# A change to a kernel

A Trainium2 kernel in raw Bass. Each change is traced through the code before it is run; then its result is given, and at the end why.

## The inputs

From the reference program:

~~~python
D_MODEL = 1024
BATCH = 1
SEQ = 512
DEPTH = 1
D_MIX = D_MODEL
ATT_HEADS = 8
ATT_KV_HEADS = 2
ATT_HEAD_DIM = 64
ATT_GROUP = ATT_HEADS // ATT_KV_HEADS
WINDOW = 128
ATT_BLOCK = WINDOW
ROPE_THETA = 10000.0
MLSTM_HEADS = 4
MLSTM_V_DIM = D_MIX // 2 // MLSTM_HEADS
MLSTM_QK_DIM = MLSTM_V_DIM // 2
MLSTM_CHUNK = 64
CONV_WIDTH = 4
F_BIAS_LO = 3.0
F_BIAS_HI = 6.0
PEER_HEADS = 8
PEER_KEYS = 128
PEER_EXPERTS = PEER_KEYS * PEER_KEYS
PEER_QUERY_DIM = 256
PEER_HALF = PEER_QUERY_DIM // 2
PEER_TOPK = 16
PEER_BLOCK = 64
N_MOD = 6
NORM_EPS = 1e-6
ATT_WIDTH = ATT_HEADS * ATT_HEAD_DIM
ATT_KV_WIDTH = ATT_KV_HEADS * ATT_HEAD_DIM
MLSTM_QK_WIDTH = MLSTM_HEADS * MLSTM_QK_DIM
MLSTM_WIDTH = MLSTM_HEADS * MLSTM_V_DIM
IN_SIZES = (ATT_WIDTH, ATT_KV_WIDTH, ATT_KV_WIDTH, MLSTM_QK_WIDTH, MLSTM_QK_WIDTH, MLSTM_WIDTH, MLSTM_HEADS, MLSTM_HEADS, MLSTM_WIDTH)
IN_SPLITS = tuple(int(s) for s in np.cumsum(IN_SIZES)[:-1])
D_IN = int(sum(IN_SIZES))
~~~

The reference program's inputs, by name, type and shape:

~~~text
x: float32 [1, 512, 1024]
c: float32 [1, 1024]
positions: int32 [1, 512]
w_mod: float32 [1, 1024, 6144]
b_mod: float32 [1, 6144]
g_pre_mix: float32 [1, 1024]
g_post_mix: float32 [1, 1024]
w_in: float32 [1, 1024, 2312]
conv_w: float32 [1, 4, 512]
b_igate: float32 [1, 4]
b_fgate: float32 [1, 4]
mlstm_norm_g: float32 [1, 4, 128]
att_sinks: float32 [1, 8]
w_out: float32 [1, 1024, 1024]
g_pre_ffn: float32 [1, 1024]
g_post_ffn: float32 [1, 1024]
peer_wq: float32 [1, 1024, 2048]
peer_keys1: float32 [1, 8, 128, 128]
peer_keys2: float32 [1, 8, 128, 128]
peer_u: float32 [1, 16384, 1024]
peer_v: float32 [1, 16384, 1024]
~~~

## The kernel

This version passes the check below. Parts that the changes do not touch are left out, as marked.

~~~python
from contextlib import ExitStack
import concourse.bass as bass
from concourse import mybir
F32 = mybir.dt.float32
F32R = mybir.dt.float32r
I32 = mybir.dt.int32
U32 = mybir.dt.uint32
ALU = mybir.AluOpType
ACT = mybir.ActivationFunctionType
AX = mybir.AxisListType.X
P = 128
T = 512
NT = T // P
D = 1024
DC = D // P
# ... lines 16 to 20 left out
EPS = 1e-6
# ... lines 22 to 27 left out
PH, PK, PTOP = 8, 128, 16
NE = PK * PK
NBLK = NE // P
CAND = [(a, b) for a in range(PTOP) for b in range(PTOP) if (a + 1) * (b + 1) <= PTOP]
NCAND = len(CAND)
K = PH * PTOP
NA, NB = P, 64
T0 = NA + NB
TD = T - T0
KB = K * NB // P
# ... lines 38 to 42 left out
NBG = NBLK // BG
NHOT = 4
RING = 4
PE_BLOCK, PE_STEP = 4.8, 0.92
LEAD = 56
SEL_AT = {0: 12, 1: 26, 2: 32, 3: 39}
G_END = LEAD - 6
LESS = 40
DVE_BEHIND = 11.0
ROWS_LEAD, ROWS_TAIL = (14, 26), 62
NF = NBLK - LEAD
# ... lines 54 to 59 stand in the diff
EIDX_B_AT = RG
LATE = 2
def tile_of(m):
    return 1 if m < STEPS_OF[1] else 2 if m < STEPS_OF[1] + STEPS_OF[2] else 3
def spread(n, turns):
    at = [i * n // len(turns) for i in range(len(turns) + 1)]
    return {t: at[i + 1] - at[i] for i, t in enumerate(turns)}
def gate_steps():
    steps, m = [[] for _ in range(LEAD)], 0
    ends = {1: SEL_AT[2], 2: SEL_AT[3], 3: G_END}
    for t in (1, 2, 3):
# ... lines 71 to 74 left out
def rows_by_turn():
# ... lines 76 to 78 left out
    n |= spread(NROWS - sum(ROWS_LEAD) - ROWS_TAIL, range(LEAD, NBLK))
    n |= spread(ROWS_TAIL, range(NBLK, END - 1))
    return n
STEPS, ROWS_AT = gate_steps(), rows_by_turn()
TURN_OF = [turn for turn in range(END) for _ in range(ROWS_AT[turn])]
class Chain:
# ... lines 85 to 89 left out
    def wait(self):
        self.eng.wait_ge(self.sem, self.n)
    def __call__(self, ins):
        self.put(ins)
        self.wait()
class Banks:
    def __init__(self, psum, order, full, free):
        self.psum, self.full, self.free, self.n = psum, full, free, len(full)
        self.number = {name: i for i, name in enumerate(order)}
        assert len(self.number) == len(order)
# ... lines 100 to 115 left out
def rsqrt(nc, step, y, a, half_a, t):
    step(nc.vector.tensor_scalar(t.bitcast(U32), a.bitcast(U32), 1, None, ALU.logical_shift_right))
    step(nc.vector.tensor_scalar(y.bitcast(I32), t.bitcast(I32), -1.0, float(0x5F3759DF), ALU.mult, ALU.add))
    step(nc.vector.tensor_scalar(half_a, a, -0.5, None, ALU.mult))
    for _ in range(3):
        step(nc.vector.tensor_tensor(t, y, y, ALU.mult))
        step(nc.vector.tensor_tensor(t, t, half_a, ALU.mult))
        step(nc.vector.scalar_tensor_tensor(out=y, in0=t, scalar=1.5, in1=y, op0=ALU.add, op1=ALU.mult))
def mix_block(nc, A, keep):
    x_sb, hT, ident, cols, gg2 = keep["x"], keep["hT"], keep["ident"], keep["cols"], keep["gg2"]
    with ExitStack() as ctx:
# ... lines 127 to 132 left out
        mod_no = {m: i for i, m in enumerate(mods)}
# ... lines 134 to 137 left out
        slab_no = {s: i for i, s in enumerate(slabs)}
# ... lines 139 to 171 left out
        g_post = sb("g_post", [P, D])
        gg1 = sb("gg1", [P, D])
        m_norm = sb("m_norm", [P, MH * MV])
        stat = sb("stat", [P, 5, 16])
# ... lines 176 to 186 left out
        both = sb("both", [P, NT, D])
        q_rot = both[:, :, 0:512]
        wide = both[:, :, 512:1024]
# ... lines 190 to 199 left out
        x_halves = x_sb[:].rearrange("p t (i n) -> p (t i) n", i=2)
# ... lines 201 to 216 left out
        names = ("rows_in bc_in small_in dve_chain act_chain pool_chain consts xn_ready mods_made beside_in angles trig_done "
                 "hT_ready f_abs f_exp f_ln gates_done diag_done em_done conv_pad conv_done silu_e mqk_ready "
                 "g_post2_in decay_done qrot_done krot_done v_done att_max att_exp att_normed mh_done o_gate_done mix_sq xn2_ready").split()
        S = {n: sem(n) for n in names}
        block = ctx.enter_context(nc.Block())
        def slab_of(name):
            if name[0] == "mod" and EARLY <= mod_no[name] < BESIDE:
                return x_sb[:].rearrange("p t (i n) -> p (t i) n", i=2)
# ... lines 225 to 235 left out
        def x_new(t):
            return late[:, t * D:(t + 1) * D]
        @block.sync
        def _(sp):
            for t in range(NT):
                sp.dma_start(x_sb[:, t, :], A["x"][0, t * P:(t + 1) * P, :]).then_inc(x_in[t], 16)
            sp.dma_start(rows[0:48, :], A["b_mod"][0].rearrange("(r p) -> r p", p=P)).then_inc(S["rows_in"], 16)
            sp.dma_start(rows[48:56, :], A["g_pre_mix"][0].rearrange("(r p) -> r p", p=P)).then_inc(S["rows_in"], 16)
            sp.dma_start(rows[56:64, :], A["g_pre_ffn"][0].rearrange("(r p) -> r p", p=P)).then_inc(S["rows_in"], 16)
            sp.dma_start(rows[64:80, :], A["conv_w"][0].rearrange("j (r p) -> (j r) p", p=P)).then_inc(S["rows_in"], 16)
            sp.dma_start(rows[80:88, :], A["c"][0].rearrange("(r p) -> r p", p=P)).then_inc(S["rows_in"], 16)
            for n, name in enumerate(slabs):
                if n >= NW:
                    old = slabs[n - NW]
                    if old[0] != "mod":
                        bk.wait_full(sp, *last_use[old])
                    else:
                        sp.wait_ge(S["mods_made"], mod_no[old] + 1)
                if name[0] == "mod":
                    src, c0, w = A["w_mod"], name[1] * D + name[2] * 512, 512
# ... lines 256 to 260 left out
                sp.dma_start(slab_of(name)[:, :, 0:w],
                             src[0, :, c0:c0 + w].rearrange("(c p) n -> p c n", p=P)).then_inc(slab_in[n % NW], 16)
            sp.wait_ge(S["decay_done"], MH * NT)
            for t in range(NT):
                sp.dma_start(x_sb[:, t, :], A["x"][0, t * P:(t + 1) * P, :]).then_inc(x_in[t], 16)
# ... lines 266 to 300 left out
        def _(pe):
            mm, tr = nc.tensor.matmul, nc.tensor.transpose
# ... lines 303 to 404 left out
            def att_values(n):
# ... lines 406 to 416 left out
                pe.wait_ge(S["v_done"], NT)
# ... lines 418 to 510 left out
        def _(act):
# ... lines 512 to 547 left out
            def att_exp(n):
                act.wait_ge(S["att_max"], n + 1)
                keys = P if n == 0 else 2 * P
                for h in range(HEADS):
                    func(sc[:, n % 2, h, 0:keys], sc[:, n % 2, h, 0:keys], ACT.Exp, bias=mx[:, n % 2, 1, h:h + 1],
                         accum_out=mx[:, n % 2, 3, h:h + 1])
# ... lines 554 to 602 left out
            def mix_squares(t):
                for h in range(2):
                    bk.wait_full(act, "out", h, t)
                    func(sc[:, 0, 0:2, :], bk("out", h, t).rearrange("p (a b) -> p a b", a=2), ACT.Square,
                         accum_out=stat[:, 0, 2 * t + h:2 * t + h + 1]).then_inc(S["mix_sq"], 1)
# ... lines 608 to 624 left out
        def _(dve):
# ... lines 626 to 636 left out
            for t in range(NT):
                v.tensor_scalar(both[:, t, :], x_sb[:, t, :], stat[:, 1, t:t + 1], None, ALU.mult).then_inc(S["xn_ready"], 1)
# ... lines 639 to 678 left out
            for h in range(2):
# ... lines 680 to 684 left out
                for c in range(4 * h, 4 * h + 4):
                    bk.wait_released(dve, "xT", c)
                    v.tensor_scalar(hT[:, c, :], hT[:, c, :], cols[:, 8 * SCALE1 + c:8 * SCALE1 + c + 1],
                                    cols[:, 8 * SHIFT1 + c:8 * SHIFT1 + c + 1], ALU.mult, ALU.add).then_inc(S["hT_ready"], 1)
# ... lines 689 to 751 left out
            for t in range(NT):
# ... lines 753 to 758 left out
                v.tensor_copy(v_att[:, t, :, :, :], bk("kv", t)[:, P:2 * P].rearrange("p (g d) -> p g d", g=KV).unsqueeze(2)
                              .broadcast_to([P, KV, 2, DH])).then_inc(S["v_done"], 1)
# ... lines 761 to 763 left out
                v.tensor_tensor(dst, dst, tmp, ALU.add).then_inc(S["krot_done"], 1)
# ... lines 765 to 901 left out
            for t in range(NT):
                dve.wait_ge(S["mix_sq"], 2 * t + 2)
                step(v.tensor_tensor(stat[:, 0, 8 + t:9 + t], stat[:, 0, 2 * t:2 * t + 1], stat[:, 0, 2 * t + 1:2 * t + 2], ALU.add))
                mean_to_rstd(D, 1, 8 + t)
                for h in range(2):
                    at = slice(h * 512, h * 512 + 512)
                    ins = v.scalar_tensor_tensor(out=x_new(t)[:, at], in0=bk("out", h, t), scalar=stat[:, 1, 8 + t:9 + t],
# ... lines 909 to 913 left out
                step(v.tensor_tensor(x_sb[:, t, :], x_sb[:, t, :], x_new(t), ALU.add))
                step(v.tensor_tensor_reduce(out=x_new(t), in0=x_sb[:, t, :], in1=x_sb[:, t, :], scale=1.0, scalar=0.0,
                                            op0=ALU.mult, op1=ALU.add, accum_out=stat[:, 0, 12 + t:13 + t]))
                mean_to_rstd(D, 1, 12 + t)
                v.tensor_scalar(x_new(t), x_sb[:, t, :], stat[:, 1, 12 + t:13 + t], None, ALU.mult).then_inc(S["xn2_ready"], 1)
            bk.wait_full(dve, "h2T", 3, 1)
            for c in range(4, DC):
                ins = v.tensor_scalar(hT[:, c, 3 * P:T], bk("h2T", 3, 1)[:, (c - 4) * P:(c - 3) * P],
                                      cols[:, SCALE2 * 8 + c:SCALE2 * 8 + c + 1], cols[:, SHIFT2 * 8 + c:SHIFT2 * 8 + c + 1],
                                      ALU.mult, ALU.add)
            bk.release(ins, "h2T", 3, 1)
def largest(v, step, rows):
    for values, indices, src, spare in rows:
        step.put(v.max(values[:, 0:8], src))
    step.wait()
# ... lines 929 to 932 left out
    step.wait()
    for values, indices, src, spare in rows:
        step.put(v.max(values[:, 8:16], spare))
    step.wait()
    for values, indices, src, spare in rows:
        step.put(v.max_index(indices[:, 8:16], values[:, 8:16], spare))
    step.wait()
RECTS = [(0, 1, 0, 8), (1, 1, 0, 4), (2, 2, 0, 2), (4, 4, 0, 1),
         (0, 1, 8, 8), (1, 1, 4, 4), (2, 1, 2, 3), (3, 1, 2, 2), (4, 1, 1, 2), (5, 3, 1, 1), (8, 8, 0, 1)]
FIRST = sum(nr * nb for r, nr, b0, nb in RECTS[:4])
def query_block(nc, A, keep, s_all):
    hT, ident, hH, hL, h_rows = keep["hT"], keep["ident"], keep["hH"], keep["hL"], keep["h_rows"]
    val, idx = keep["val"], keep["idx"]
    with ExitStack() as ctx:
# ... lines 947 to 950 left out
        M = 2 * PH
# ... lines 952 to 969 left out
        def _(sp):
            for s in range(M // 2):
                if s == 1:
                    for half, name in enumerate(("peer_keys1", "peer_keys2")):
                        sp.dma_start(keys[:].rearrange("p (h two) d -> p h two d", two=2)[:, :, half, :],
                                     A[name][0].rearrange("h k d -> k h d")).then_inc(keys_in, 16)
                if s >= 2:
                    sp.wait_ge(wq_lo, s - 1)
                sp.dma_start(wq[:, s % 2, :, :], A["peer_wq"][0, :, s * 2 * P:(s + 1) * 2 * P]
                             .rearrange("(c p) n -> p c n", p=P)).then_inc(wq_in[s % 2], 16)
            for n in range(RING):
                sp.dma_start(keep["ring"][:, n, :], A["peer_u"][0, n * P:(n + 1) * P, :]).then_inc(keep["u_in"][n], 16)
        @block.scalar
        def _(act):
# ... lines 984 to 995 left out
            for i in range(2):
                bk.wait_full(act, "hb", i)
                bk.release(func(keep["h_rows_b"][0:NB, i * 512:(i + 1) * 512], bk("hb", i)[0:NB, :], ACT.Copy), "hb", i)
# ... lines 999 to 1031 left out
        def _(pe):
            mm, tr = nc.tensor.matmul, nc.tensor.transpose
# ... lines 1034 to 1037 left out
            for i in range(2):
                for k in range(4):
                    last = tr(bk("hb", i)[0:NB, k * P:(k + 1) * P], hT[:, 4 * i + k, NA:NA + NB], ident[:])
                bk.done(last, "hb", i)
            def query(m):
# ... lines 1043 to 1046 left out
                for c in range(DC):
                    if m == 0:
                        pe.wait_ge(h_lo, c // 2 + 1)
                    for h in (hH, hL):
                        mm(bk("q", m), wqH[:, s % 2, c, at], h[:, c, :], start=(c == 0 and h is hH), stop=False)
                pe.wait_ge(wq_lo, s + 1)
                for c in range(DC):
                    last = mm(bk("q", m), wqL[:, s % 2, c, at], hH[:, c, :], start=False, stop=(c == DC - 1))
# ... lines 1055 to 1062 left out
            for m in range(M):
# ... lines 1064 to 1068 left out
                for t in range(NT):
                    last = mm(bk("s", m)[:, t * P:(t + 1) * P], qT[:, m % 2, t * P:(t + 1) * P], keysT[:, m, :],
                              start=True, stop=True)
                bk.done(last, "s", m)
def peer_block(nc, A, keep, s_all, S_dram, G_dram, out):
    x_sb, gg2, ident, hH, hL, h_rows = (keep[n] for n in ("x", "gg2", "ident", "hH", "hL", "h_rows"))
    val, idx, ub = keep["val"], keep["idx"], keep["ring"]
    with ExitStack() as ctx:
# ... lines 1077 to 1082 left out
        M = 2 * PH
        pool_a = s_all[:].rearrange("p m t k -> p (m t k)")
        vb = pool_a[:, 0:4 * D].rearrange("p (q d) -> p q d", q=RING)
        onehot = pool_a[:, 0:NHOT * GT * 2 * P].rearrange("p (b k i n) -> p b k i n", b=NHOT, k=GT, i=2)
        y0 = pool_a[:, 4 * D:6 * D].rearrange("p (i d) -> p i d", i=2)
        hit_of = lambda nh, n: pool_a[:, 4 * D:4 * D + nh * 8 * n].rearrange("p (a k n) -> p a k n", a=nh, k=8)
        work = pool_a[:, 4 * D + 32 * NCAND:4 * D + (32 + PH) * NCAND].rearrange("p (a n) -> p a n", a=PH)
        act_out = pool_a[:, 6 * D:6 * D + 2 * TD].rearrange("p (b t) -> p b t", b=2)
        a = pool_a[:, 6 * D + 2 * TD:6 * D + 4 * TD].rearrange("p (b t) -> p b t", b=2)
        fold = pool_a[:, 6 * D + 4 * TD + 4 * P:6 * D + 4 * TD + 4 * P + 3 * NB]
        stage = sb("stage", [P, 2, NBLK, TB])
        gbuf = stage[:].rearrange("p g i t -> p g (i t)").rearrange("p g (q b t) -> p g q b t", q=NTB, b=BG)
        more_rows = sb("more_rows", [P, RG - 4, D])
        H = sb("hi_slots", [P, 2, D], F32R)
        L = sb("lo_slots", [P, 2, D], F32R)
# ... lines 1098 to 1100 left out
        both = spare[:, 0:M * NCAND].rearrange("p (x n) -> p x n", x=M)
        cv, ci = both[:, 0:PH, :], both[:, PH:M, :]
        posf, chosen = (spare[:, 2 * PH * NCAND + i * K:2 * PH * NCAND + (i + 1) * K].rearrange("p (h k) -> p h k", h=PH) for i in range(2))
        dots = sb("dots", [P, K + KB])
        coef = sb("coef", [P, K + KB])
        eidx = sb("eidx", [P, K + KB], U32)
        gate_b = sb("gate_b", [P, KB])
        top = sb("top", [P, NT, PH, PTOP])
        pos = sb("top_pos", [P, PH, PTOP], U32)
        chosen_u = sb("chosen_u", [P, 2, K], U32)
        tsum = sb("tsum", [P, 2, NT, PH])
        sel = sb("sel", [P, NT - 1, 2, K])
# ... lines 1113 to 1115 left out
        minus_one = sb("minus_one", [P, P], F32R)
        stat = sb("y_stat", [P, 5, 8])
        y = ub
        yc, sq = vb[:, 1, :], vb[:, 0, 0:512]
        ps = ctx.enter_context(nc.psum_tensor("peer_psum", [P, 8, 512], F32))
        uT_of = lambda b: ps[:, 2 * b:2 * b + 2, :].rearrange("p a n -> p (a n)")
        y_bank = lambda g, h: ps[:, 2 * g + h, :]
        rows_in, s_stored, g_stored, g_in = sems("rows_in", RG), sems("s_stored", 2), sems("g_stored", 2), sems("g_in", 2)
        u_in, v_in, s_loaded, out_done = keep["u_in"], sems("v_in", RING), sems("s_loaded", RING), sems("out_done", NT)
        (iota_ready, consts, chain, top_ready, gate_exp, sel_ready, selT_full, selT_done, hot_dve, g_full,
         g_staged, eidx_ready, eidx_b_in, hb_in, row_done, dots_gelu, coef_ready) = (sem(n) for n in (
# ... lines 1127 to 1136 stand in the diff
        def y_of(t, h):
            return y0[:, 0, h * 512:(h + 1) * 512] if t == 0 else ps[:, 6 + h, :] if t == 1 else y_bank(t - 2, h)
        def slot_of(w):
            return 1 if w < NF - 1 else (w - NF + 1) % 2
        def wait_slot(eng, w):
            if w == 0:
                eng.wait_ge(u_done, LEAD)
            elif w < NF - 1:
                eng.wait_ge(v_done, w)
            elif w == NF - 1:
                eng.wait_ge(u_done, NBLK)
            else:
                eng.wait_ge(v_done, w - 1)
        block = ctx.enter_context(nc.Block())
        @block.sync
        def _(sp):
            def load_u(n):
                sp.dma_start(ub[:, n % RING, :], A["peer_u"][0, n * P:(n + 1) * P, :]).then_inc(u_in[n % RING], 16)
            def load_v(w):
                sp.dma_start(vb[:, w % RING, :], A["peer_v"][0, ORDER[w] * P:(ORDER[w] + 1) * P, :]).then_inc(v_in[w % RING], 16)
            def load_g(i):
                sp.dma_start(gbuf[:, i % 2, :, :, :].rearrange("p q b t -> p (q b t)"),
                             G_dram[ORDER[BG * i] // BG].rearrange("p q n -> p (q n)")).then_inc(g_in[i % 2], 16)
            sp.dma_start(keep["h_rows_b"][NB:P, :], keep["h_rows_b"][0:NB, :]).then_inc(hb_in, 16)
            for it in range(LEAD):
                sp.wait_ge(u_turned, it + 1)
                load_u(it + RING)
                sp.wait_ge(s_ready, it + 1)
                sp.dma_start(S_dram[it], act_out[:, it % 2, :]).then_inc(s_stored[it % 2], 16)
                for m in STEPS[it]:
                    if m % (TB // GT) == TB // GT - 1:
                        q = m // (TB // GT)
                        sp.wait_ge(g_staged, m + 1)
                        sp.dma_start(G_dram[:, :, q:q + 1, :].rearrange("g p a n -> p g (a n)"),
                                     stage[:, q % 2, :, :].rearrange("p (g i) t -> p g (i t)", g=NBG)).then_inc(g_stored[q % 2], 16)
                if it == G_END + 2:
                    for i in range(2):
                        sp.wait_ge(g_stored[i], 16 * (NTB // 2))
                    load_g(0)
                    sp.wait_ge(g_full, GSTEPS)
# ... lines 1177 to 1179 left out
            for i in range(2):
                sp.wait_ge(s_stored[i], 16 * (LEAD // 2))
            for n in range(LEAD, END):
                if n + RING < NBLK:
                    sp.wait_ge(u_turned, n + 1)
                    load_u(n + RING)
                w = n - LEAD - 1
                if 0 <= w and w + RING < NBLK:
                    sp.wait_ge(a_ready, w + 1)
                    if w + RING >= NF:
                        sp.dma_start(s_in[:, w % RING, :], S_dram[ORDER[w + RING]]).then_inc(s_loaded[w % RING], 16)
                    if w % BG == BG - 1 and w // BG + 2 < NBG:
# ... lines 1192 to 1199 stand in the diff
        @block.gpsimd
        def _(pool):
            nc.gpsimd.iota(iota_i[:], pattern=[[1, P]], base=0, channel_multiplier=0).then_inc(iota_ready, 1)
            pool.wait_ge(eidx_ready, 1)
            for j in range(NROWS):
                if j == EIDX_B_AT:
                    pool.wait_ge(eidx_ready, 2)
                    pool.dma_start(eidx[NB:P, K:K + KB], chosen_u[0:NB, 0, KB:K]).then_inc(eidx_b_in, 16)
                if j == K:
                    pool.wait_ge(eidx_b_in, 16)
                if j == K + 1:
                    pool.wait_ge(sel_ready, 2)
                    pool.dma_start(gate_b[NB:P, :], top[0:NB, 1, :, :].rearrange("p h k -> p (h k)")[:, KB:K]).then_inc(eidx_b_in, 16)
                if j >= RG:
                    pool.wait_ge(row_done, j - RG + 1)
                table, k = ("peer_u", j) if j < K + KB else ("peer_v", j - K - KB)
# ... lines 1216 to 1218 left out
        def _(act):
            func = nc.scalar.activation
            def lead_high(n):
                act.wait_ge(u_turned, n + 1)
                if n >= 2:
                    act.wait_ge(u_done, n - 1)
                func(H[:, n % 2, :], uT_of(n % 2), ACT.Copy).then_inc(u_high, 1)
            def lead_low(n):
                act.wait_ge(u_less, n + 1)
                func(L[:, n % 2, :], uT_of(n % 2), ACT.Copy).then_inc(u_low, 1)
            def gelu(n, bank):
                act.wait_ge(u_done, n + 1)
                if 2 <= n < LEAD + 2:
                    act.wait_ge(s_stored[n % 2], 16 * (n // 2))
                elif n >= LEAD + 2:
                    act.wait_ge(a_ready, n - 1 - LEAD)
                func(act_out[:, n % 2, :], ps[:, bank, 0:TD], ACT.Gelu).then_inc(s_ready, 1)
# ... lines 1236 to 1241 left out
            def value_high(w):
                act.wait_ge(v_in[w % RING], 16 * (w // RING + 1))
                wait_slot(act, w)
                func(H[:, slot_of(w), :], vb[:, w % RING, :], ACT.Copy).then_inc(v_hi, 1)
# ... lines 1246 to 1260 left out
            for n in range(LEAD, END):
                w = n - LEAD - 1
                if LEAD < n <= NBLK:
                    gelu(n - 1, 6 + (n - 1) % 2)
                if n < NBLK:
                    act.wait_ge(half_turned, n - LEAD + 1)
                    act.wait_ge(u_done, n)
                    func(H[:, 0, 0:512], ps[:, 6 + n % 2, :], ACT.Copy).then_inc(ua_high, 1)
                if 0 <= w < NBLK and n >= NBLK:
                    value_high(w)
                if 0 <= w < NBLK:
                    act.wait_ge(a_ready, w + 1)
                    if w >= 2:
                        act.wait_ge(v_done, w - 1)
                    func(aHL[:, w % 2, :, 0], a[:, w % 2, :], ACT.Copy).then_inc(a_hi, 1)
                if n < NBLK:
                    act.wait_ge(u_turned, n + 1)
                    func(H[:, 0, 512:D], ps[:, 7 - n % 2, :], ACT.Copy).then_inc(ub_high, 1)
                if 0 <= w < NBLK and n < NBLK:
                    value_high(w)
                for i, last in enumerate((K, K + KB)):
# ... lines 1282 to 1293 stand in the diff
                    func(sq[:], y_of(t, h), ACT.Square, accum_out=stat[:, 0, 2 * i + h:2 * i + h + 1]).then_inc(y_sq, 1)
                    act.wait_ge(y_sq, 2 * i + h + 1)
        @block.tensor
        def _(pe):
            mm, tr = nc.tensor.matmul, nc.tensor.transpose
            def wait_low(n):
                if n < LESS:
                    pe.wait_ge(u_low, n + 1)
                else:
                    pe.wait_ge(u_low_late, n - LESS + 1)
            def lead_turn(n):
                b = n % 2
# ... lines 1306 to 1308 left out
                for c in range(DC):
                    last = mm(uT_of(b)[:, c * P:(c + 1) * P], ub[:, n % RING, c * P:(c + 1) * P], ident[:], is_transpose=True,
                              start=(c % 4 == 0), stop=(c % 4 == 3), skip_group_check=True)
                last.then_inc(u_turned, 1)
            def lead_less(n):
                pe.wait_ge(u_high, n + 1)
                for i in range(2):
                    last = mm(ps[:, 2 * (n % 2) + i, :], minus_one[:], H[:, n % 2, i * 512:(i + 1) * 512],
                              start=False, stop=True, skip_group_check=True)
                last.then_inc(u_less, 1)
            def scores_high(bank, b):
                for c in range(DC):
                    for h in (hH, hL):
                        mm(ps[:, bank, 0:TD], H[:, b, c * P:(c + 1) * P], h[:, c, T0:T], start=(c == 0 and h is hH), stop=False)
            def scores_low(bank, b):
                for c in range(DC):
                    last = mm(ps[:, bank, 0:TD], L[:, b, c * P:(c + 1) * P], hH[:, c, T0:T], start=False, stop=(c == DC - 1))
                last.then_inc(u_done, 1)
            def gates(m):
# ... lines 1328 to 1330 left out
                for k in range(GT):
                    last = mm(ps[:, 6 + m % 2, :].rearrange("p (i t) -> p t i", t=GT)[:, k, :], onehot[:, m % NHOT, k, 0, :],
                              onehot[:, m % NHOT, k, 1, :], start=True, stop=True)
                last.then_inc(g_full, 1)
            def turn_choice(t):
                pe.wait_ge(sel_ready, t + 1)
                pe.wait_ge(g_staged, sum(STEPS_OF[k] for k in range(1, t)))
# ... lines 1338 to 1344 left out
            for it in range(LEAD):
                if it + 1 < LEAD:
                    lead_turn(it + 1)
                pe.wait_ge(u_high, it + 1)
                if it >= 2:
                    pe.wait_ge(s_ready, it - 1)
# ... lines 1351 to 1360 left out
            def turn(n, half):
                for c in range(4):
                    last = tr(ps[:, 6 + (n + half) % 2, c * P:(c + 1) * P], ub[:, n % RING, (4 * half + c) * P:(4 * half + c + 1) * P], ident[:])
                last.then_inc((half_turned, u_turned)[half], 1)
            def value(w, part):
                s, b, first, final = slot_of(w), w % 2, w == 0, w == NBLK - 1
                aH, aL = aHL[:, b, :, 0], aHL[:, b, :, 1]
                both = aHL[:, b, 0:NB, :].rearrange("p t i -> p (t i)")
                if part == 0:
                    pe.wait_ge(v_hi, w + 1)
                    pe.wait_ge(a_hi, w + 1)
                    for g in range(2):
                        for h in range(2):
                            mm(y_bank(g, h), aH[:, NB + g * P:NB + (g + 1) * P], H[:, s, h * 512:(h + 1) * 512], start=first, stop=False)
                else:
                    pe.wait_ge(a_lo, w + 1)
                    for h in range(2):
                        mm(y_bank(2, h), both, H[:, s, h * 512:(h + 1) * 512], start=first, stop=False)
                    for g in range(2):
# ... lines 1380 to 1390 stand in the diff
                w = n - LEAD - 2
                if w == 0:
                    pe.wait_ge(s_ready, LEAD)
                if n < NBLK:
                    pe.wait_ge(u_in[n % RING], 16 * (n // RING + 1))
                    turn(n, 0)
                if w >= 0:
                    value(w, 0)
                if n < NBLK:
                    if n > LEAD:
                        pe.wait_ge(s_ready, n)
# ... lines 1402 to 1404 left out
                if n < NBLK:
                    pe.wait_ge(ua_high, n - LEAD + 1)
                    pe.wait_ge(ub_high, n - LEAD + 1)
                    pe.wait_ge(ua_low, n - LEAD + 1)
                    scores_high(6 + n % 2, 0)
                    pe.wait_ge(ub_low, n - LEAD + 1)
                    scores_low(6 + n % 2, 0)
            pe.wait_ge(row_done, NROWS)
            for h in range(2):
                pe.wait_ge(yc_done, h + 1)
                mm(ps[:, 6 + h, :], fold[:, 0:P], y0[:, 1, h * 512:(h + 1) * 512], start=True, stop=False)
                mm(ps[:, 6 + h, :], fold[:, NB:3 * NB], yc[:, h * 512:(h + 1) * 512], start=False, stop=True).then_inc(folded, 1)
        @block.vector
        def _(dve):
# ... lines 1419 to 1422 left out
            rest = pool_a[:, 4 * D:4 * D + NT * P].rearrange("p (t n) -> p t n", t=NT)
            for m in range(M - LATE, M):
                largest(v, step, [(val[:, t, 0, m, :], idx[:, t, m, :], s_all[:, m, t, :], rest[:, t, :]) for t in range(NT)])
            v.memset(fold[:, NB:2 * NB], 0.0)
            v.tensor_tensor(fold[:, 0:NB], ident[:, 0:NB], ident[:, NB:P], ALU.add)
            pairs = ident[:].rearrange("p (t i) -> p t i", i=2)
            step(v.tensor_tensor(fold[:, 2 * NB:3 * NB], pairs[:, :, 0], pairs[:, :, 1], ALU.add))
            rows_taken = 0
            def take_row():
                nonlocal rows_taken
                j = rows_taken
                rows_taken += 1
                if j == K:
                    dve.wait_ge(hb_in, 16)
                for i, last in enumerate((K, K + KB)):
                    if j == K + KB + i * K:
# ... lines 1439 to 1444 left out
                        v.tensor_tensor(coef[:, i * K:last], coef[:, i * K:last], g, ALU.mult).then_inc(coef_ready, 1)
                        dve.wait_ge(coef_ready, i + 1)
                dve.wait_ge(rows_in[j % RG], 16 * (j // RG + 1))
                if j < K + KB:
                    v.tensor_tensor_reduce(out=rows_of(j), in0=rows_of(j), in1=(h_rows if j < K else keep["h_rows_b"])[:], scale=1.0,
                                           scalar=0.0, op0=ALU.mult, op1=ALU.add, accum_out=dots[:, j:j + 1]).then_inc(row_done, 1)
                    return
                k = j - K - KB
                i, c = (0 if k < K else 1), coef[:, k:k + 1]
                if k in (0, K):
                    v.tensor_scalar(y0[:, i, :], rows_of(j), c, None, ALU.mult).then_inc(row_done, 1)
                else:
                    dve.wait_ge(row_done, j)
                    v.scalar_tensor_tensor(out=y0[:, i, :], in0=rows_of(j), scalar=c, in1=y0[:, i, :],
                                           op0=ALU.mult, op1=ALU.add).then_inc(row_done, 1)
            def settle(t):
                tops, s = top[:, t, :, :], lambda i: tsum[:, i, t, :]
                dve.wait_ge(gate_exp, t + 1)
                step(v.tensor_reduce(s(0), tops, AX, ALU.add))
                step(v.reciprocal(s(1), s(0)))
                ins = v.tensor_tensor(tops, tops, s(1).unsqueeze(2).broadcast_to([P, PH, PTOP]), ALU.mult)
                if t == 1:
                    step(ins)
                    ins = v.tensor_copy(gate_b[0:NB, :], tops.rearrange("p h k -> p (h k)")[0:NB, 0:KB])
                ins.then_inc(sel_ready, 1)
            def choice_turned(t):
                dve.wait_ge(selT_full, t)
                d0, n, c0 = (0, NB, NB) if t == 1 else (NB + (t - 2) * P, P, 0)
# ... lines 1473 to 1485 left out
            def lead_low(n):
                b = n % 2
                dve.wait_ge(u_high, n + 1)
                v.tensor_tensor(L[:, b, :], uT_of(b), H[:, b, :].bitcast(F32), ALU.subtract).then_inc(u_low_late, 1)
            clock, due, blk = DVE_BEHIND, 0.0, 0
            def lead_block():
# ... lines 1492 to 1508 left out
                for _ in range(ROWS_AT[it]):
# ... lines 1510 to 1516 left out
            for t in range(NT):
# ... lines 1518 to 1520 left out
                i1 = found.rearrange("p (h two) k -> p h two k", two=2)[:, :, 0, :]
                step(v.tensor_scalar(i1, i1, float(PK), None, ALU.mult))
                x1, x2 = (val[:, t, :, :, :].rearrange("p i (h two) k -> p (i h) two k", two=2)[:, :, i, :] for i in range(2))
                at = 0
                for r, nr, b0, nb in RECTS:
                    step.put(v.tensor_tensor(both[:, :, at:at + nr * nb].rearrange("p x (a b) -> p x a b", a=nr),
                                             x1[:, :, r:r + nr].unsqueeze(3).broadcast_to([P, M, nr, nb]),
                                             x2[:, :, b0:b0 + nb].unsqueeze(2).broadcast_to([P, M, nr, nb]), ALU.add))
                    at += nr * nb
                    beside(0.27, cap)
                step.wait()
# ... lines 1532 to 1534 left out
                for h, nh, k, n in ((0, PH, 0, FIRST), (0, 4, 8, NCAND), (4, 4, 8, NCAND)):
# ... lines 1536 to 1541 left out
                    step(v.tensor_reduce(chosen[:, h:h + nh, k:k + 8], hit, AX, ALU.add))
                    beside(us, cap)
                slots = chosen.rearrange("p h k -> p (h k)")
                if t == 0:
                    v.tensor_copy(eidx[:, 0:K], slots).then_inc(eidx_ready, 1)
                else:
# ... lines 1548 to 1550 left out
                    if t == 1:
                        step.put(ins)
                        v.tensor_copy(eidx[0:NB, K:K + KB], slots[0:NB, 0:KB])
                        step.wait()
                        dve.sem_inc(eidx_ready, 1)
                    else:
                        step(ins)
                    for i, (op, by) in enumerate(((ALU.bitwise_and, PK - 1), (ALU.logical_shift_right, 7))):
                        step(v.tensor_scalar(chosen_u[:, 1, :], chosen_u[:, 0, :], by, None, op))
                        step(v.tensor_copy(sel[:, t - 1, i, :], chosen_u[:, 1, :]))
                step(v.tensor_copy(tsum[:, 0, t, :], top[:, t, :, 0]))
                v.tensor_tensor(top[:, t, :, :], top[:, t, :, :], tsum[:, 0, t, :].unsqueeze(2).broadcast_to([P, PH, PTOP]),
                                ALU.subtract).then_inc(top_ready, 1)
                beside(1.5, cap)
            while blk < LEAD:
                lead_block()
            def value_low(w):
# ... lines 1568 to 1573 stand in the diff
                if n < NBLK:
                    dve.wait_ge(ua_high, n - LEAD + 1)
                    v.tensor_tensor(L[:, 0, 0:512], ps[:, 6 + n % 2, :], H[:, 0, 0:512].bitcast(F32), ALU.subtract).then_inc(ua_low, 1)
                if 0 <= w < NBLK:
                    if w < NF:
                        dve.wait_ge(s_ready, LEAD + w + 1)
                        src = act_out[:, (LEAD + w) % 2, :]
                    else:
                        dve.wait_ge(s_loaded[w % RING], 16 * ((w - NF) // RING + 1))
                        src = s_in[:, w % RING, :]
                    g = (w // BG) % 2
                    dve.wait_ge(g_in[g], 16 * (w // (2 * BG) + 1))
                    if w >= 2:
                        dve.wait_ge(a_hi, w - 1)
                    v.tensor_tensor(a[:, w % 2, :].rearrange("p (q t) -> p q t", t=TB), src.rearrange("p (q t) -> p q t", t=TB),
                                    gbuf[:, g, :, w % BG, :], ALU.mult).then_inc(a_ready, 1)
                if n < NBLK:
# ... lines 1591 to 1593 left out
                    dve.wait_ge(ub_high, n - LEAD + 1)
                    v.tensor_tensor(L[:, 0, 512:D], ps[:, 7 - n % 2, :], H[:, 0, 512:D].bitcast(F32), ALU.subtract).then_inc(ub_low, 1)
                    if left > 1:
                        take_row()
                        left -= 1
                elif w < NBLK:
                    value_low(w)
                if 0 <= w < NBLK:
                    dve.wait_ge(a_hi, w + 1)
                    v.tensor_tensor(aHL[:, w % 2, :, 1], a[:, w % 2, :], aHL[:, w % 2, :, 0].bitcast(F32), ALU.subtract).then_inc(a_lo, 1)
                if n < NBLK:
                    if left > 1:
                        take_row()
                        left -= 1
                    if w >= 0:
# ... lines 1609 to 1624 stand in the diff
    with ExitStack() as ctx:
        def sb(name, shape, dt=F32):
            return ctx.enter_context(nc.sbuf_tensor(name, shape, dt))
        keep = dict(x=sb("x_sb", [P, NT, D]), hT=sb("hT", [P, DC, T]), ident=sb("ident", [P, P]),
                    cols=sb("cols", [P, 88]), gg2=sb("gg2", [P, D]))
        S_dram = nc.dram_tensor("gelu_table", (LEAD, P, TD), F32, kind="Internal").ap()
        G_dram = nc.dram_tensor("gate_table", (NBG, P, NTB, BG * TB), F32, kind="Internal").ap()
        mix_block(nc, A, keep)
        s_all = sb("s_all", [P, 2 * PH, NT, P])
        keep["ring"] = sb("ring", [P, RING, D])
        keep["u_in"] = [ctx.enter_context(nc.semaphore(f"u_in{i}")) for i in range(RING)]
        keep["hH"] = sb("hH", [P, DC, T], F32R)
        keep["hL"] = sb("hL", [P, DC, T], F32R)
        keep["h_rows"] = sb("h_rows", [P, D])
        keep["h_rows_b"] = sb("h_rows_b", [P, D])
# ... lines 1640 to 1646 left out
def kernel(**inputs):
# ... lines 1648 to 1659 left out
    out = nc.dram_tensor("out_0", (1, T, D), F32, kind="ExternalOutput").ap()
# ... lines 1661 to 1663 left out
~~~

## The check

Each version is built for the chip and then run in the instruction-level simulator with its race detector on. The run must end, and the outputs must be finite and agree with the reference within bounds. A version can fail by a data race, a semaphore race, a deadlock, NaN or inf, wrong values, a read of memory that it has not written, or a refusal by the build. The simulator fills memory that was never written with NaN and refuses most reads of bytes that still belong to an earlier tile.

## Change 1, to the kernel above

~~~diff
--- before.py
+++ after.py
@@ -54,6 +54,7 @@
 END = LEAD + 2 + NBLK
 ORDER = list(range(LEAD, NBLK)) + list(range(LEAD))
 TILES = [0, 2, 3, 1]
+FIN = NBLK + 4
 RG = 6
 NROWS = 2 * (K + KB)
 STEPS_OF = {1: NB // GT, 2: P // GT, 3: P // GT}
@@ -1127,10 +1128,10 @@
              "iota_ready", "peer_consts", "x_dve_chain", "top_ready", "gate_exp", "sel_ready", "selT_full", "selT_done", "hot_dve",
              "g_full", "g_staged", "eidx_ready", "eidx_b_in", "hb_in", "row_done", "dots_gelu",
              "coef_ready"))
-        (u_turned, half_turned, u_high, u_less, u_low, u_low_late, ua_high, ua_low, ub_high, ub_low, u_done, s_ready, v_hi, v_lo, v_done,
+        (u_turned, half_turned, u_high, u_less, u_low, u_low_late, ua_high, ua_low, ub_high, ub_low, u_done, s_ready, v_hi, v_lo, v_done, c_done,
          a_ready, a_hi, a_lo, yc_done, folded, y_sq, out_ready) = (sem(n) for n in (
              "u_turned", "half_turned", "u_high", "u_less", "u_low", "u_low_late", "ua_high", "ua_low", "ub_high", "ub_low", "u_done", "s_ready",
-             "v_hi", "v_lo", "v_done", "a_ready", "a_hi", "a_lo", "yc_done", "folded", "y_sq", "out_ready"))
+             "v_hi", "v_lo", "v_done", "c_done", "a_ready", "a_hi", "a_lo", "yc_done", "folded", "y_sq", "out_ready"))
         def rows_of(j):
             q = j % RG
             return keep["hT"][:].rearrange("p (q a) t -> p q (a t)", q=4)[:, q, :] if q < 4 else more_rows[:, q - 4, :]
@@ -1192,8 +1193,11 @@
                         load_g(w // BG + 2)
                     sp.wait_ge(v_lo, w + 1)
                     load_v(w + RING)
-            for i, t in enumerate(TILES):
-                sp.wait_ge(out_ready, i + 1)
+                if n == FIN + 8:
+                    sp.wait_ge(out_ready, 1)
+                    sp.dma_start(out[0, 0:P, :], y[:, 0, :]).then_inc(out_done[0], 16)
+            for i, t in enumerate(TILES[1:]):
+                sp.wait_ge(out_ready, i + 2)
                 sp.dma_start(out[0, t * P:(t + 1) * P, :], y[:, t, :]).then_inc(out_done[t], 16)
             for t in range(NT):
                 sp.wait_ge(out_done[t], 16)
@@ -1282,12 +1286,17 @@
                     if n == TURN_OF[last - 1] + 1:
                         act.wait_ge(row_done, last)
                         func(coef[:, i * K:last], dots[:, i * K:last], ACT.Gelu).then_inc(dots_gelu, 1)
-            act.wait_ge(v_done, NBLK)
+                if n == FIN:
+                    act.wait_ge(row_done, K + KB + K)
+                    for h in range(2):
+                        func(y[:, 1, 0:512], y_of(0, h), ACT.Square, accum_out=stat[:, 0, h:h + 1]).then_inc(y_sq, 1)
+                        act.wait_ge(y_sq, h + 1)
+            act.wait_ge(c_done, 1)
             act.wait_ge(v_lo, NBLK)
             for h in range(2):
                 func(yc[:, h * 512:(h + 1) * 512], y_bank(2, h), ACT.Copy).then_inc(yc_done, 1)
-            act.wait_ge(row_done, NROWS)
-            for i, t in enumerate(TILES):
+            act.wait_ge(v_done, NBLK)
+            for i, t in enumerate(TILES[1:], 1):
                 for h in range(2):
                     if t == 1:
                         act.wait_ge(folded, h + 1)
@@ -1380,11 +1389,13 @@
                         for h in range(2):
                             mm(y_bank(g, h), aL[:, NB + g * P:NB + (g + 1) * P], H[:, s, h * 512:(h + 1) * 512], start=False, stop=False)
                     pe.wait_ge(v_lo, w + 1)
+                    for h in range(2):
+                        last = mm(y_bank(2, h), both, L[:, s, h * 512:(h + 1) * 512], start=False, stop=final)
+                    if final:
+                        last.then_inc(c_done, 1)
                     for g in range(2):
                         for h in range(2):
-                            mm(y_bank(g, h), aH[:, NB + g * P:NB + (g + 1) * P], L[:, s, h * 512:(h + 1) * 512], start=False, stop=final)
-                    for h in range(2):
-                        last = mm(y_bank(2, h), both, L[:, s, h * 512:(h + 1) * 512], start=False, stop=final)
+                            last = mm(y_bank(g, h), aH[:, NB + g * P:NB + (g + 1) * P], L[:, s, h * 512:(h + 1) * 512], start=False, stop=final)
                     last.then_inc(v_done, 1)
             pe.wait_ge(g_staged, GSTEPS)
             for n in range(LEAD, END):
@@ -1568,6 +1579,11 @@
                 dve.wait_ge(v_hi, w + 1)
                 s = slot_of(w)
                 v.tensor_tensor(L[:, s, :], vb[:, w % RING, :], H[:, s, :].bitcast(F32), ALU.subtract).then_inc(v_lo, 1)
+            def rstd(i0, i1):
+                step(v.tensor_reduce(stat[:, 1, i0:i1], stat[:, 0, 2 * i0:2 * i1].rearrange("p (t h) -> p t h", h=2), AX, ALU.add))
+                step(v.tensor_scalar(stat[:, 2, i0:i1], stat[:, 1, i0:i1], 1.0 / D, EPS, ALU.mult, ALU.add))
+                rsqrt(nc, step, stat[:, 1, i0:i1], stat[:, 2, i0:i1], stat[:, 3, i0:i1], stat[:, 4, i0:i1])
+            rows_by_fin = sum(ROWS_AT[n] for n in range(FIN))
             for n in range(LEAD, END):
                 w = n - LEAD - 1
                 left = ROWS_AT[n]
@@ -1609,16 +1625,22 @@
                         value_low(w)
                 for _ in range(left):
                     take_row()
-            assert rows_taken == NROWS
-            dve.wait_ge(row_done, NROWS)
-            for i, t in enumerate(TILES):
+                if n == FIN + 1:
+                    step(v.tensor_tensor(y[:, 0, :], y0[:, 0, :], gg2[:], ALU.mult))
+                if n == FIN + 2:
+                    dve.wait_ge(y_sq, 2)
+                    rstd(0, 1)
+                if n == FIN + 4:
+                    v.scalar_tensor_tensor(out=y[:, 0, :], in0=y[:, 0, :], scalar=stat[:, 1, 0:1], in1=x_sb[:, 0, :],
+                                           op0=ALU.mult, op1=ALU.add).then_inc(out_ready, 1)
+            assert rows_taken == NROWS and rows_by_fin >= K + KB + K
+            for i, t in enumerate(TILES[1:], 1):
                 for h in range(2):
                     dve.wait_ge(y_sq, 2 * i + h + 1)
                     step.put(v.tensor_tensor(y[:, t, h * 512:(h + 1) * 512], y_of(t, h), gg2[:, h * 512:(h + 1) * 512], ALU.mult))
-            step(v.tensor_reduce(stat[:, 1, 0:NT], stat[:, 0, :].rearrange("p (t h) -> p t h", t=NT), AX, ALU.add))
-            step(v.tensor_scalar(stat[:, 2, 0:NT], stat[:, 1, 0:NT], 1.0 / D, EPS, ALU.mult, ALU.add))
-            rsqrt(nc, step, stat[:, 1, 0:NT], stat[:, 2, 0:NT], stat[:, 3, 0:NT], stat[:, 4, 0:NT])
-            for i, t in enumerate(TILES):
+            step.wait()
+            rstd(1, NT)
+            for i, t in enumerate(TILES[1:], 1):
                 v.scalar_tensor_tensor(out=y[:, t, :], in0=y[:, t, :], scalar=stat[:, 1, i:i + 1], in1=x_sb[:, t, :],
                                        op0=ALU.mult, op1=ALU.add).then_inc(out_ready, 1)
 def build(nc, A, out):
~~~

### Trace

1. Hunks in order.
- `FIN = NBLK + 4`: with NE = 16384, NBLK = 128, so FIN = 132, END = 186, NF = 72.
- One semaphore `c_done` is added.
- SP: at n = 140 it waits `out_ready` 1 and stores `y[:, 0, :]`. The tail handles TILES[1:] = [2, 3, 1].
- ACT: at n = 132 it squares y0 tile 0 into `y[:, 1, 0:512]`, with `stat[:, 0, 0:2]` and `y_sq`. The tail waits `c_done`, then `v_done`, and drops `row_done` NROWS.
- PE: the L products of banks 4 and 5 move before those of banks 0-3. `c_done` sits on the last of the first group, `v_done` on the last of the second.
- DVE: helper `rstd`; early work at n = 133, 134 and 136; the tail covers columns 1 to 3 of stat and drops `row_done` NROWS.

2. Names. Both the tuple and the string list place `c_done` directly after `v_done`, so every later name keeps its semaphore. In Python, `if final: last.then_inc(c_done, 1)` acts on the matmul for h = 1 of bank 5, then `last` is rebound by the g loop. No matmul carries both increments.

3. PE order. For w = 0, the H products set `start=first` on banks 0-3 in part 0 and on banks 4 and 5 in part 1, all before the L products. The moved matmuls have start=False, and each bank's own sequence is unchanged. For w = 127 they carry stop=True in each bank. Operands `both` and L are covered by `a_lo` w+1 and `v_lo` w+1, both still ahead. `v_done` remains on the last matmul of the block, and the Trainium skill's TensorE page says matmuls complete in program order, so `v_done` w+1 still covers the reads of `both`, aH, H and L. Slot reuse through `wait_slot` is intact.

4. Does ACT copy banks 4 and 5 too early? `c_done` 1 comes after the final write of bank 5, and that of bank 4 precedes it. PE may meanwhile write banks 0-3. The Trainium skill's PSUM page makes a collision a matter of one bank × quadrant; these banks differ. `yc` is `vb[:, 1, :]`. Its last tenant is w = 125, read by `value_high` on ACT and `value_low` on DVE. `act.wait_ge(v_lo, NBLK)` follows all the DVE reads, and each of those waited on `v_hi`. The copy is ordered.

5. ACT then waits `v_done` 128 before squaring tiles 2 and 3 from banks 0-3, which were written after `c_done`. The `sq` scratch is `vb[:, 0, 0:512]`, disjoint from yc, so the fold matmul reading yc is unaffected. Tile 1 waits `folded` h+1. PE's fold into banks 6 and 7 needs `row_done` NROWS and `yc_done`. Banks 6 and 7 had their last reader in gelu(127) at ACT turn 128, before `yc_done` in the ACT stream.

6. Is y0 tile 0 finished when ACT reads it? K = 128 and KB = 64, so rows j = 192..319 go to `y0[:, 0]` and j = 320..383 to `y0[:, 1]`. Row 319 raises `row_done` to 320, and the wait is K + KB + K = 320. Nothing writes `y0[:, 0]` afterwards, since `i = 0 if k < K else 1`. ACT's read is exact.

7. How many rows exist by turn 132? The tail share is 62 rows over turns 128..184, 57 turns. 384 - 62 = 322 belong to earlier turns (part of `rows_by_turn` is left out, but the total is asserted equal to NROWS). Turns 128..131 add 4·62//57 = 4, giving 326. The assert `rows_by_fin >= 320` holds, and ACT's wait can be met by DVE turns before 132.

8. DVE at n = 133 reads `y0[:, 0, :]`. Its own row 319 must be complete, since queue order alone does not make a same-engine read safe. Row 321 waited `row_done` 321, and at least 326 rows were taken by then. That closes the read-after-write. ACT only reads y0 at the same time.

9. The destinations are in the u ring. `y[:, 0]` is slot 0, last filled by block 124; `y[:, 1]` is slot 1, last filled by block 125. The last `load_u` is at n = 123. PE waits `u_in` for each block before turning it. ACT at n = 125 waits `u_turned` 126 before turn 132, which orders its scratch write after PE's reads. DVE waits `ub_high` at n = 124, which ACT raised after `u_turned` 125. No printed later access uses these slots as u data, and rows live in hT and `more_rows`.

10. Scratch reuse. The two squares write `y[:, 1, 0:512]` in succession, separated by `act.wait_ge(y_sq, h + 1)`. DVE writes tile 1 there only in the tail, after `y_sq` ≥ 7, far above 2.

11. Stat bytes. `rstd(0, 1)` waits `y_sq` 2, reduces `stat[:, 0, 0:2]` viewed as [P, 1, 2] and writes column 0 of rows 1 to 4, each through `step`, which waits. At n = 136 the final op reads `stat[:, 1, 0:1]` and `y[:, 0]`, both waited. `rstd(1, 4)` reads columns 2:8, six values as [P, 3, 2], and writes 1:4. ACT fills 2i+h for i = 1..3, which is 2..7. The scalar for tile t is column i in the same enumeration. `stat` is 8 wide, so all is in bounds.

12. Counts of `y_sq`: 2 at FIN, then 3..8 in the tail; DVE waits 3..8. Each DVE PSUM read of bank (t, h) follows ACT's completed square of it while ACT moves to another bank. The puts are closed by the new `step.wait()`. Removing DVE's `row_done` NROWS wait matters only for y0, and the tail tiles 2, 3 and 1 are read from PSUM; the fold's read of `y0[:, 1]` keeps PE's own wait.

13. Could the new waits form a cycle? ACT turn 132 has w = 75: it needs `a_ready` 76 from DVE turn 132 and `v_done` 74 from PE turn 131. DVE turn 134 waits on ACT turn 132, which needs no DVE turn above 132. SP at n = 140 has already waited `v_lo` 84, raised in DVE turn 140, so `out_ready` 1 from turn 136 is already issued. The ACT tail waits `c_done` while PE's last block needs `a_lo` and `v_lo` 128, which come before it. PE then waits rows, all taken by turn 184. The graph only runs forward.

14. Stores. `out_ready` goes 1 for tile 0, then 2, 3, 4 for tiles 2, 3, 1. SP waits i + 2 = 2, 3, 4 over the same order, so each store follows its own tile. Each `out_done[t]` gets one 16. `y[:, 0]` is not rewritten after its store starts. The early output uses `gg2` and `x_sb[:, 0, :]` as the old tail did, and no printed peer_block line writes either.

15. Operand legality. The new ops outside `rsqrt` are fp32 SBUF tensor_tensor, scalar_tensor_tensor, tensor_scalar and reduce on 128 partitions from partition 0, and a Square with an accumulator. All start in one quadrant. The fp32 scratch is 512 wide, matching y_of.

16. Weighing. No fault was found. The riskiest new access is ACT's scratch write together with its early read of `y0[:, 0]`, closed by `act.wait_ge(row_done, K + KB + K)` and by the earlier `act.wait_ge(u_turned, n + 1)`. The copy of banks 4 and 5 under `c_done` is next, closed by bank separation and in-order matmul completion. The remaining doubt lies in the left-out lines. The forecast is a pass.

Verdict before the run: it passes the check (chance of passing: 92 in 100).

### Result

The version passed the check. It also gave the right result on a Trainium2 chip.

## Why change 1 passed

A near version failed with a data race:

~~~text
PsumBankConflict: PSUM bank conflict (core 0): Activation READ(peer_psum) and the earlier DVE READ(peer_psum) both use PSUM bank 0, partitions 0-31, and nothing orders them: the earlier instruction is DVE instruction #2695 and engine Activation is only synchronized with DVE instructions through #2692.
Prior Instruction I-19047 : DVE TensorTensor wait:S[v_done]>=128 out=[dt.float32@ring_set+2048:[[4096, 128], [1, 512]]] in=[dt.float32@peer_psum_set:[[4096, 128], [1, 512]], dt.float32@gg2_set:[[1024, 128], [1, 512]]] op=AluOpType.mult  update:S[x_dve_chain]++1
[cut]
~~~

From that version to this one:

~~~diff
--- before.py
+++ after.py
@@ -1635,11 +1635,8 @@
                                            op0=ALU.mult, op1=ALU.add).then_inc(out_ready, 1)
             assert rows_taken == NROWS and rows_by_fin >= K + KB + K
-            dve.wait_ge(v_done, NBLK)
             for i, t in enumerate(TILES[1:], 1):
                 for h in range(2):
-                    if t == 1:
-                        dve.wait_ge(folded, h + 1)
+                    dve.wait_ge(y_sq, 2 * i + h + 1)
                     step.put(v.tensor_tensor(y[:, t, h * 512:(h + 1) * 512], y_of(t, h), gg2[:, h * 512:(h + 1) * 512], ALU.mult))
-            dve.wait_ge(y_sq, 2 * NT)
             step.wait()
             rstd(1, NT)
~~~

The easiest place to break is the tail, where ACT squares a tile from PSUM and DVE multiplies the same banks by `gg2`. For t = 2, `y_of(2, 0)` is `y_bank(0, 0)`, bank 0. `v_done` orders both engines behind PE but not against each other. The passing loop has `dve.wait_ge(y_sq, 2 * i + h + 1)`: ACT's Square of that half raises `y_sq`, so DVE reads the bank only after ACT has left it. The values are 3 to 8, because the two increments at `FIN` were already counted.

The near version replaced those waits with one on `v_done`, plus `folded` for tile 1. Its message names exactly this pair: a DVE multiply with `wait:S[v_done]>=128` reading the start of `peer_psum`, and an Activation read of bank 0, with nothing ordering them. The rule comes from the message and from the Trainium skill's PSUM page, which counts two reads of one bank × quadrant as a collision.

Tile 0 needs no such bank order, since it sits in `y0` in SBUF. Its early read is kept right by `act.wait_ge(row_done, K + KB + K)`, 320 rows, the last of which is j = 319. The copy of banks 4 and 5 under `c_done` can overlap PE writes only in other banks: 0 to 3, and bank 6 once `yc_done` 1 has been raised.

The trace in hindsight. The forecast was right. Step 12 decided it: each DVE PSUM read follows ACT's completed square of that bank. Steps 4 and 6 close the two new early reads; 62 rows over 57 tail turns, 326 rows before turn 132 and the 320 threshold all recount.

Step 5 is false in "Banks 6 and 7 had their last reader in gelu(127)": gelu(127) reads bank 7, while bank 6 is last read as `ps[:, 7 - n % 2, :]` at n = 127 by ACT and DVE. PE's waits on `ub_high` and `ub_low` order those reads, so its conclusion stands.

Step 7 rested partly on the left-out lines of `rows_by_turn`, and step 9 on printed accesses only; the pass settles these for the simulator, and the chip run gave the right result.

To carry over. When a kernel's tail is split so that two engines read the same PSUM results, check that one engine's read of each bank waits for the other's, even though both only read, and that the wait values still match once earlier increments have been counted.
